# A change to a kernel

A Trainium2 kernel in raw Bass. Each change is traced through the code before it is run; then its result is given, and at the end why.

## The inputs

From the reference program:

~~~python
D_MODEL = 1024
BATCH = 1
SEQ = 256
DEPTH = 2
M_HEADS = 4
M_HEAD_DIM = 128
M_WIDTH = M_HEADS * M_HEAD_DIM
M_CONV = 4
M_CHUNK = 128
M_INIT = -1e30
ROPE_DIM = 64
ROPE_THETA = 10000.0
S_HEADS = 8
S_HEAD_DIM = ROPE_DIM
S_WIDTH = S_HEADS * S_HEAD_DIM
S_KV_RANK = 256
IDX_HEADS = 4
IDX_DIM = ROPE_DIM
IDX_TOPK_MAX = 256
S_QBLOCK = 64
DA_HEADS = 4
DA_HEAD_DIM = ROPE_DIM
DA_V_DIM = 2 * DA_HEAD_DIM
DA_WIDTH = DA_HEADS * DA_V_DIM
DA_QBLOCK = 128
N_BRANCH = 3
BRANCH_WIDTH = 512
FF_DIM = ((8 * D_MODEL + 3 * 256 - 1) // (3 * 256)) * 256
EPS = 1e-6
_SEG_SIZES = (
    2 * M_WIDTH,
    M_WIDTH,
    M_WIDTH,
    2 * M_HEADS,
    S_WIDTH,
    S_KV_RANK,
    IDX_HEADS * IDX_DIM,
    IDX_DIM,
    IDX_HEADS,
    2 * DA_HEADS * DA_HEAD_DIM,
    2 * DA_HEADS * DA_HEAD_DIM,
    DA_WIDTH,
    N_BRANCH * D_MODEL,
)
IN_COLS = sum(_SEG_SIZES)
RET_HEADS = 4
RET_QK_DIM = D_MODEL // RET_HEADS
RET_V_DIM = 2 * RET_QK_DIM
RET_V_TOTAL = RET_HEADS * RET_V_DIM
def setup_inputs(seed=0):
    out = dict(first_inputs(seed))
    for name, value in second_inputs(seed + 1).items():
        if name != "x":
            out[name + "_2"] = value
    return out
def setup_inputs(seed=0):
    import zlib
    import numpy as np
    out = dict(_drawn_inputs(seed))
    spreads = {}
    factors = {'b_gate': 2.691,
     'dsa_kv_norm_g': 3.349,
     'dsa_q_norm_g': 3.19,
     'dsa_k_norm_g': 8.0,
     'norm_ffn0_2': 3.4,
     'norm_final_2': 22.844,
     'norm_mix0_2': 4.488,
     'norm_mix1_2': 8.0,
     'norm_ffn1_2': 64.0}
    for name, (base, spread) in spreads.items():
        noise = np.random.default_rng([zlib.crc32(name.encode()), seed]).standard_normal(out[name].shape)
        drawn = base * np.exp(spread * noise) if base else spread * noise
        out[name] = __import__('jax').numpy.asarray(drawn.astype(out[name].dtype))
    for name, factor in factors.items():
        out[name] = (out[name] * factor).astype(out[name].dtype)
    return out
~~~

## The kernel

This version passes the check below. Parts that the changes do not touch are left out, as marked.

~~~python
import math
from contextlib import ExitStack
import numpy as np
import concourse.bass as bass
from concourse import mybir
F32 = mybir.dt.float32
F32R = mybir.dt.float32r
I32 = mybir.dt.int32
ALU = mybir.AluOpType
ACT = mybir.ActivationFunctionType
AX = mybir.AxisListType
P = 128
D = 1024
KT = D // P
SEQ = 256
TT = SEQ // P
DEPTH = 2
# ... lines 18 to 27 left out
C_QK, C_V, C_O, C_IF = 0, 1024, 1536, 2048
C_SQ, C_CKV, C_IQ, C_IK, C_IW, C_DQ, C_DK, C_DV, C_G = 2056, 2568, 2824, 3080, 3144, 3148, 3660, 4172, 4684
IN_COLS = 7756
FF1 = 2816
RH = 4
D_FF = 3584
NE = 8
UNIT = 2048
RING = 6
# ... lines 37 to 43 stand in the diff
PARAMS = 6
GROUPS = D_FF // HALF
EXPERT_SPLIT = NE * 6 * GROUPS
ZW = IN_COLS - C_O + 4
ZF = TT * ZW
# ... lines 49 to 62 left out
class Signal:
    def __init__(self, name, sem):
        self.name, self.sem = name, sem
        self.marked, self.seen = 0, {}
    def tick(self, n=1):
        self.marked += n
        return n
class Engine:
    def __init__(self, eng, name, points):
        self.eng, self.name = eng, name
        self.points, self.at_point = points, {}
    def next(self, sig, n=1):
        sig.seen[self.name] = sig.seen.get(self.name, 0) + n
        return sig.seen[self.name]
    def latest(self, sig):
        return sig.marked
    def point(self, name, sig):
        i = self.at_point[name, sig.name] = self.at_point.get((name, sig.name), -1) + 1
        return self.points[name][i][sig.name]
def build(nc, a, out, token_rows, expert_rows):
    ctx = ExitStack()
    with ctx:
        def sb(name, shape, dt=F32):
            return ctx.enter_context(nc.sbuf_tensor(name, shape, dt))
        def signal(name):
            return Signal(name, ctx.enter_context(nc.semaphore(name)))
# ... lines 89 to 95 left out
        x = sb("x_resid", [P, TT, D])
# ... lines 97 to 108 left out
        fin_g = ybuf[:, K2_COLS:K2_COLS + D]
# ... lines 110 to 133 left out
        with ExitStack() as room:
            oT_high = room.enter_context(nc.sbuf_tensor("oT_high", [P, 2 * KT, SEQ], F32R))
            xs_low = oT_high[:, 0:KT, :]
            xnT_low = oT_high[:, KT:2 * KT, :]
        xs = sb("xs", [P, TT, D])
        xnT = sb("xnT", [P, KT, SEQ])
# ... lines 140 to 156 left out
        with ExitStack() as ffns:
# ... lines 158 to 160 left out
            split = fx("split", [P, SPLITS, 2, UNIT])
# ... lines 162 to 184 left out
        at_gates = 4 * (C_G - C_O)
# ... lines 186 to 191 left out
        gates_high = [overlay("gates_high0", 4 * (C_IF - C_O), [P, UNIT], F32R),
                      overlay("gates_high1", at_tile + 4 * (C_IF - C_O), [P, UNIT], F32R),
                      overlay("gates_high2", at_heads + 4 * UNIT, [P, UNIT], F32R)]
        spare_high = [overlay(f"spare_high{i}", i * at_tile + at_gates + 4 * D, [P, UNIT], F32R) for i in range(TT)]
        gate_in_high = overlay("gate_in_high", at_heads, [P, KT, SEQ], F32R)
# ... lines 197 to 203 left out
        rk = xnT
# ... lines 205 to 207 left out
        ysb = xnT[:, :, :].rearrange("p (s k) t -> p s (k t)", s=2)
        R_LOGIT, R_RANK, R_M0, R_M1, R_TMP, R_MASK, R_GATE, R_SLOT = range(8)
        zeros = table2[:, 0:D]
        def gathered(c, tt):
            return table2[:, tt * D:(tt + 1) * D] if c else xs[:, tt, :]
# ... lines 213 to 223 left out
        for_act = signal("bank_for_act")
        for_dve = signal("bank_for_dve")
        act_freed = signal("act_emptied")
        dve_freed = signal("dve_emptied")
        high_act = signal("weights_high")
        half_high = signal("half_unit_high")
        half_low = signal("half_unit_low")
        low_made = signal("weights_low")
        column_high = signal("column_unit_high")
        column_low = signal("column_unit_low")
        mix_high_made = signal("mixer_inputs_high")
        gate_in_low = signal("gate_inputs_low")
        x_low = signal("inputs_low")
        hidden_low = signal("hidden_low")
        act_step = signal("act_step")
        dve_step = signal("dve_step")
        setup_dve = signal("setup_by_dve")
        squares = signal("squares_summed")
        mean_sq = signal("mean_square")
        root = signal("root")
# ... lines 244 to 290 left out
        def place_split(m, shape):
            k, c = shape
            return [split[:, split_place(m), i, 0:k * c].rearrange("p (k c) -> p k c", k=k) for i in range(2)]
# ... lines 294 to 301 left out
                whole = [late_halves[h % HALVES][:, i * (UNIT // 2):(i + 1) * (UNIT // 2)] for i in range(2)]
            else:
                whole = [halves[:, half_place(h), i, :] for i in range(2)]
            return [w.rearrange("p (k c) -> p k c", k=KT) for w in whole] if by_column else whole
        def column_place(c):
# ... lines 307 to 317 stand in the diff
        z_v, z_o = (C_V, 512), (C_O, 512)
        z_if_sq, z_ckv, z_index, z_dq, z_dk, z_dv = [(C_IF + 440 * i, min(440, C_G - C_IF - 440 * i)) for i in range(6)]
        def score_bank(j):
            return (0, P, range(j, 8, 2)) if j < 2 else (1, SEQ, range(j // 4 * 4 + j % 2, j // 4 * 4 + 4, 2))
        groups1 = [(512 * i, 512) for i in range(5)] + [(2560, 256)]
# ... lines 323 to 335 left out
        def _(eng):
# ... lines 337 to 346 left out
            place_free = {}
# ... lines 348 to 371 left out
                    unit_read.append((half_low, h + 1))
                eng.wait_ge(half_low.sem, h + 1)
                return place_half(h, by_column)
            def take_column(shape):
# ... lines 376 to 383 stand in the diff
                eng.wait_ge(column_low.sem, c + 1)
                whole = (column_place(c)[:, 0:k * width], ring_low[:, n % RING, 0:k * width])
                return [v.rearrange("p (k c) -> p k c", k=k) for v in whole]
            def half_done(ins=None, sig=None):
                if ins is not None:
                    ins.then_inc(used.sem, used.tick())
                half_read.append((sig or used, (sig or used).marked))
# ... lines 391 to 393 left out
            def fill(pool):
                i = turn.get(pool, 0)
# ... lines 396 to 399 left out
            def hand(ins, b, who):
                sig, banks = (for_act, act_banks) if who == "act" else (for_dve, dve_banks)
                ins.then_inc(sig.sem, sig.tick())
                banks.append(b)
                last[b] = [(act_freed if who == "act" else dve_freed, sig.marked)]
# ... lines 405 to 407 left out
            def mm(o, l, r, first, final, **kw):
                return nc.tensor.matmul(o, l, r, start=first, stop=final, **kw)
            def point(name):
                points.setdefault(name, []).append(
                    {act_freed.name: for_act.marked, dve_freed.name: for_dve.marked})
            def read(ins, units):
                if ins is not None:
                    ins.then_inc(used.sem, used.tick())
                    unit_read.extend([(used, used.marked)] * units)
            def read_by(sig, units):
                unit_read.extend([(sig, sig.marked)] * units)
            def columns_done(sig, units):
                read_by(sig, units)
                column_read.extend([(sig, sig.marked)] * units)
            def split_done(sig, units):
                split_read.extend([(sig, sig.marked)] * units)
            def mm3(o, l, r, first, final):
                mm(o, l(0), r(0), first, False)
# ... lines 426 to 438 left out
            def norm_transposes(late=False, idle=(0, 0)):
# ... lines 440 to 444 left out
                for kp in range(4):
                    if late and kp % 2 == 0:
                        eng.wait_ge(dve_freed.sem, half_added[kp // 2])
# ... lines 448 to 450 left out
            def give_low(b):
                last[b].append((x_low, x_low.marked + x_low.tick()))
# ... lines 453 to 458 left out
            def input_split():
# ... lines 460 to 464 left out
                inputs_at[0] = x_low.marked - 3
            def turn_residual(h):
                eng.wait_ge(dve_freed.sem, half_added[h])
                turn_input(x, (2 * h, 2 * h + 1), HIGH if h else ALL)
                if h == 0:
                    inputs_at[0] = x_low.marked - 1
# ... lines 471 to 475 left out
            def feature_split(who):
# ... lines 477 to 486 left out
                half_done(sig=for_act if who == "act" else for_dve)
            def chunk_split(who):
# ... lines 489 to 498 left out
                half_done(sig=for_act)
            def to_x_split(lhs, ntile, ready, name="out"):
# ... lines 501 to 512 left out
                for h in range(2):
# ... lines 514 to 523 left out
                    half_added[h] = for_dve.marked
                half_done(sig=for_dve)
# ... lines 526 to 529 left out
            def xnT_wait():
                point("xnT")
                eng.wait_ge(act_freed.sem, pe.point("xnT", act_freed))
                eng.wait_ge(dve_freed.sem, pe.point("xnT", dve_freed))
            def xn_tile(k, tt):
                return xnT[:, k, tt * P:(tt + 1) * P]
            def chunk_tiles(n, bias=None):
                views = [take((4, n)), take((4, n))]
                for tt in range(TT):
                    b = fill(ALL)
                    if bias is not None:
                        mm(bank[b][:, 0:n], bias_row[:, bias:bias + 1].broadcast_to([P, P]), bias_parts[:, 0:n], True, False)
                    for k in range(KT):
                        ins = mm(bank[b][:, 0:n], xn_tile(k, tt), views[k // 4][:, k % 4, :],
                                 k == 0 and bias is None, k == KT - 1)
                    hand(ins, b, "act")
                    if tt == TT - 1:
                        read_by(for_act, 2)
                    yield
            def chunk(n):
                for _ in chunk_tiles(n):
# ... lines 551 to 553 left out
            def gate_part(i, k):
                return xnT_low[:, k, :] if i else gate_in_high[:, k, :]
            def split_chunk(n, part, bias=None):
                b = [fill(ALL) for _ in range(TT)]
                for u in range(2):
                    if bias is not None and u == 0:
                        for tt in range(TT):
                            mm(bank[b[tt]][:, 0:n], bias_row[:, bias:bias + 1].broadcast_to([P, P]), bias_parts[:, 0:n],
                               True, False)
                    w = take_column((4, n))
                    ins = []
                    for tt in range(TT):
                        c = slice(tt * P, (tt + 1) * P)
                        for k in range(4 * u, 4 * u + 4):
                            ins.append(mm3(bank[b[tt]][:, 0:n], lambda i: part(i, k)[:, c], lambda i: w[i][:, k % 4, :],
                                           k == 0 and bias is None, k == KT - 1))
                    if u == 0:
                        ins[-1].then_inc(used.sem, used.tick())
                        columns_done(used, 1)
                    else:
                        hand(ins[3], b[0], "act")
                        hand(ins[7], b[1], "act")
                        columns_done(for_act, 1)
                    yield
            def split_feature_major(who):
# ... lines 579 to 587 left out
                columns_done(for_act, 2)
            def feature_major(who, tiles=4):
                views = [take((4, 512)), take((4, 512))]
                for fp in range(2):
                    b = fill(ALL)
                    for f in range(2):
                        for k in range(KT):
                            c = (2 * fp + f) * P
                            ins = mm(bank[b][:, f * SEQ:(f + 1) * SEQ], views[k // 4][:, k % 4, c:c + P],
                                     xnT[:, k, :], k == 0, k == KT - 1)
                    hand(ins, b, who)
                read_by(for_act if who == "act" else for_dve, 2)
# ... lines 600 to 606 left out
            def gate_or_up(n, who, big=None, between=None, after_unit=None):
                b = [fill(LOW), fill(LOW)]
                shape = (4, 512) if n == 512 else (8, 256)
                for first in range(0, KT, shape[0]):
                    w = take_split(shape)
                    def body(tt):
                        c = slice(tt * P, (tt + 1) * P)
                        ins = []
                        for k in range(first, first + shape[0]):
                            input_ready(k)
                            ins.append(mm3(bank[b[tt]][:, 0:n], lambda i: parts[:, i, k, c],
                                           lambda i: w[i][:, k - first, :], k == 0, k == KT - 1))
                        return ins
                    if big is not None and inputs_at[0]:
                        eng.wait_ge(x_low.sem, inputs_at[0] + (first + shape[0]) // 2 - 1)
                        if first + shape[0] == KT:
                            inputs_at[0] = 0
                    if between is not None and first == 0:
                        body(1)
                        between()
# ... lines 627 to 629 left out
                    if first + shape[0] < KT:
# ... lines 631 to 636 left out
                split_done(for_act if who == "act" else for_dve, 1)
                point("gate" if who == "act" else "up")
            def turn_hidden(n, big=None, pool=LOW):
                eng.wait_ge(dve_freed.sem, pe.point("up", dve_freed))
# ... lines 641 to 648 left out
                for tt in (1, 0):
                    last[b[tt]].append((hidden_low, hidden_low.marked + hidden_low.tick()))
                    low_banks.append(b[tt])
            def turn_first(n, big=None):
                turn_hidden(n, big, HIGH)
                hidden_at[0] = hidden_low.marked
            def down_split(n, first, ends, big=None, units=(0, 1)):
                eng.wait_ge(hidden_low.sem, hidden_at[0])
                for u in units[:n // 256]:
                    w = take_split((2, 1024))
                    def body(tt):
                        c = slice(tt * P, (tt + 1) * P)
                        return [mm3(bank[4 + 2 * tt + h][:, :], lambda i: hidden(i, ends)[:, f, c],
                                    lambda i: w[i][:, f % 2, h * HALF:(h + 1) * HALF],
                                    first and f == 0, ends and f == n // P - 1)
# ... lines 664 to 668 left out
                if ends and n // 256 - 1 in units:
# ... lines 670 to 674 left out
                    split_done(for_dve if big is None else for_act, 1)
            def before_last(n, n_last, big=None):
# ... lines 677 to 679 left out
                hidden_at[0] = hidden_low.marked
            def ffn(groups):
                for i, (_, n) in enumerate(groups):
                    if i > 1:
                        turn_hidden(groups[i - 1][1])
                        hidden_at[0] = hidden_low.marked
                    gate_or_up(n, "act", between=None if i else lambda: turn_residual(1),
# ... lines 687 to 702 left out
            def layer(li):
# ... lines 704 to 709 left out
                def columns(z_chunk, name=None, split=False):
                    if split:
                        for _ in split_chunk(z_chunk[1], mix_part):
                            pass
                    else:
                        chunk(z_chunk[1])
                    if name:
                        point(name)
# ... lines 718 to 724 stand in the diff
                        pass
                columns(z_ckv, "ckv", True)
                columns(z_index, "index", True)
                eng.wait_ge(kvn_dve.sem, pe.next(kvn_dve))
                transposes(lambda i: yb[:, i % 2, (i // 2) * P:(i // 2 + 1) * P], 4, "dve")
                point("ckvT")
                columns(z_if_sq, "sq", True)
                eng.wait_ge(dve_freed.sem, pe.point("ckvT", dve_freed))
# ... lines 733 to 740 left out
                read_by(for_act, 1)
# ... lines 742 to 780 left out
                def turn_branch(parts=False):
                    for half in range(2):
                        transposes(lambda i: yb[:, i % 2, (2 * half + i // 2) * P:(2 * half + i // 2 + 1) * P], 4,
                                   "act")
                        if parts:
                            point("branch part")
                            give_low(last_bank[0])
                    point("branch")
# ... lines 789 to 791 left out
                def branch(br):
                    eng.wait_ge(act_freed.sem, pe.point("branch", act_freed))
                    views = [take((2, 1024)), take((2, 1024))]
                    for h in range(2):
                        for tt in range(TT):
                            if br == 2 and (h, tt) == (1, 1):
                                turn_merged(0)
                            b = fill(ALL)
                            for k in range(4):
                                ins = mm(bank[b][:, :], yT[:, br, k, tt * P:(tt + 1) * P],
                                         views[k // 2][:, k % 2, h * HALF:(h + 1) * HALF], k == 0, k == 3)
                            hand(ins, b, "dve")
                    read_by(for_dve, 2)
                def split_branch():
                    eng.wait_ge(act_freed.sem, pe.point("branch", act_freed))
                    eng.wait_ge(x_low.sem, x_low.marked)
                    w = [take_column((2, 1024)) for _ in range(2)]
                    for h in range(2):
                        for tt in range(TT):
                            b = fill(ALL)
                            for k in range(4):
                                ins = mm3(bank[b][:, :], lambda i: y1_part[i][:, k, tt * P:(tt + 1) * P],
# ... lines 814 to 819 stand in the diff
                head_scores(0)
                columns(z_dk, "dk")
                columns(z_dv, "dv")
                def turn_probs(j):
                    eng.wait_ge(prob_act.sem, 12 * li + j + 1)
# ... lines 825 to 832 stand in the diff
                    if j < 5:
# ... lines 834 to 841 stand in the diff
                    for i, h in enumerate(hs):
                        for s in range(tt + 1):
                            c = (i * (tt + 1) + s) * P
                            ins = mm(bank[bo][:, h * HD:(h + 1) * HD], pT[:, j % 2, c:c + P],
                                     kv[:, s, HALF + h * HD:HALF + (h + 1) * HD], s == 0, s == tt)
                    if j in (1, 5):
                        hand(ins, bo, "dve")
                next(between, None)
                point("dsa")
                mlstm_weights()
# ... lines 852 to 865 stand in the diff
                steps = [(0, 0), (1, 0), (1, 1)]
                def turn_diff(tt, jj):
                    eng.wait_ge(diff_dve.sem, pe.next(diff_dve))
                    transposes(lambda i: pbuf[:, 2 * (tt + jj), i * P:(i + 1) * P], 4, "act")
                    point("pT")
                turn_diff(*steps[0])
                next(between)
                next(between, None)
                half_free.append((for_act, for_act.marked))
                eng.wait_ge(act_freed.sem, pe.point("dv", act_freed))
# ... lines 876 to 888 left out
                branch(0)
                half_free.append((for_dve, for_dve.marked))
                eng.wait_ge(yb_dve.sem, pe.next(yb_dve))
                turn_branch()
                branch(2)
                half_free.append((mrg_dve, 2 * li + 2))
                merged_at = x_low.marked - 1
                def merged_ready(k):
                    if k == 1:
                        turn_merged(1)
                        half_free.append((for_act, for_act.marked))
# ... lines 900 to 925 left out
            def mlstm_values():
                eng.wait_ge(act_freed.sem, pe.point("v", act_freed))
                for h in range(4):
                    eng.wait_ge(dve_freed.sem, pe.point("weights", dve_freed))
# ... lines 930 to 956 left out
            for h in range(RH):
                eng.wait_ge(dve_freed.sem, pe.point("ret_w", dve_freed))
# ... lines 959 to 976 left out
            o_at = x_low.marked - 2 * (RH - 1) + 1
# ... lines 978 to 1014 left out
            eng.wait_ge(dve_freed.sem, pe.point("slots", dve_freed))
# ... lines 1016 to 1062 left out
            def combine(big, ends=False):
# ... lines 1064 to 1070 left out
                with eng.If(big):
                    for out in outs:
                        product(1, out, first=True, final=False)
                        product(0, out, first=False, final=True).then_inc(for_dve.sem, 1)
                with eng.Else():
                    for out in outs:
                        hand(product(0, out, first=True, final=True), out[0], "dve")
# ... lines 1078 to 1083 left out
            inputs_at[0] = x_low.marked - 3
            for e in range(NE):
                for i in range(GROUPS):
# ... lines 1087 to 1093 left out
                    elif i:
                        down_split(HALF, i == 1, False, big)
                        turn_hidden(HALF, big)
                        hidden_at[0] = hidden_low.marked
# ... lines 1098 to 1109 left out
                if e + 1 < NE:
                    inputs_at[0] = x_low.marked - 3
            combine(big_before, True)
        @block.scalar
        def _(eng):
# ... lines 1115 to 1119 left out
            def take():
                eng.wait_ge(for_act.sem, act.next(for_act))
# ... lines 1122 to 1140 left out
            def square(order):
                for tt, h in order:
                    if points_x[0]:
                        eng.wait_ge(dve_freed.sem, act.point("x", dve_freed))
# ... lines 1145 to 1172 left out
            def column_highs(count):
                for _ in range(count):
                    c = nth_column[0]
                    nth_column[0] += 1
                    n, size = unit_of_column[c]
                    eng.wait_ge(loaded[n % RING].sem, 16 * (n // RING + 1))
                    for sig, value in column_free[c]:
                        eng.wait_ge(sig.sem, value)
                    A(column_place(c)[:, 0:size], ring[:, n % RING, 0:size],
                      ACT.Copy).then_inc(column_high.sem, column_high.tick())
# ... lines 1183 to 1185 left out
            def norm(gain, evacuate=None, order=BY_TILE):
# ... lines 1187 to 1189 left out
                if evacuate is None:
                    evac_features(gain, xnT, (0, 2))
# ... lines 1192 to 1194 left out
            def expert_high(units, first=dense_splits):
                for _ in range(units):
# ... lines 1197 to 1199 left out
                    if m - SPLITS >= first:
                        sig, value = split_read[m - SPLITS]
                        eng.wait_ge(sig.sem, value)
                    A(split[:, split_place(m), 0, :], ring[:, n % RING, :],
# ... lines 1204 to 1213 left out
            def ffn_act(groups, gain, first):
# ... lines 1215 to 1217 left out
                def highs_to(count):
                    count = first + min(count, total)
                    expert_high(max(0, count - nth_split[0]), first)
# ... lines 1221 to 1235 left out
                assert nth_split[0] == first + total
# ... lines 1237 to 1263 left out
            def layer(li):
                norm(G_MIX + 8 * li, order=BY_TILE[2:] + BY_TILE[:2] if li else BY_TILE)
                eng.wait_ge(act_freed.sem, act.point("xnT", act_freed))
                eng.wait_ge(dve_freed.sem, act.point("xnT", dve_freed))
                for i in range(2):
                    A(mix_high[i][:, :, :], xnT[:, 4 * i:4 * i + 4, :], ACT.Copy).then_inc(mix_high_made.sem, mix_high_made.tick())
                column_highs(2)
                for c in range(4):
                    copy(cpad[:, 2 * c:2 * c + 2, 3:SEQ + 3], view=lambda b: b[:, :].rearrange("p (f t) -> p f t", f=2))
                    if c in (1, 3):
                        column_highs(2)
                def z_evac(col, n, func=ACT.Copy):
                    for tt in range(TT):
                        b = take()
# ... lines 1278 to 1284 stand in the diff
                    roots(o, i)
                def turned_heads(first):
                    for w in (first, first + 1):
                        for half in range(2):
                            copy(hT4[:, w, 2 * half:2 * half + 2, :].rearrange("p f t -> p (f t)"))
                def exps(highs_at=None):
                    for j in range(6):
                        if j == highs_at:
                            column_highs(1)
                        tt, ns, hs = score_bank(j)
                        eng.wait_ge(score_dve.sem, act.next(score_dve))
                        for i, h in enumerate(hs):
                            h += 8 * tt
                            s = pbuf[:, j, i * ns:(i + 1) * ns]
                            ins = A(s, s, ACT.Exp, bias=nmax[:, h:h + 1], accum_out=psum_row[:, 0, h:h + 1])
                        ins.then_inc(prob_act.sem, prob_act.tick())
                z_evac(*z_ckv)
                column_highs(2)
# ... lines 1303 to 1320 left out
                A(f, f, ACT.Ln, bias=1.0).then_inc(logf_act.sem, logf_act.tick())
                roots(hsum[:, 2, kB:kY], hsum[:, 1, kB:kY])
                for tt in range(TT):
                    copy(v_ext[:, tt, :, 0:M_DH], view=lambda b: b[:, :].rearrange("p (h d) -> p h d", h=4))
                z_evac(*z_o, ACT.Sigmoid)
                turned_heads(0)
                z_evac(*z_dq)
                exps()
# ... lines 1329 to 1352 stand in the diff
                    eng.wait_ge(dve_freed.sem, act.point("exponents", dve_freed))
# ... lines 1354 to 1365 stand in the diff
                column_highs(1)
                def last_gates(tts, i):
                    for tt in tts:
                        b = take()
                        A(zc(tt, gate_column(2) + i * HALF, HALF), b[:, :],
# ... lines 1371 to 1437 left out
            first = layer_splits * DEPTH
            expert_high(1, first)
# ... lines 1440 to 1442 left out
            expert_high(1, first)
            ffn_act(groups2, G_FFN0, first)
# ... lines 1445 to 1450 left out
            for c in range(4):
                half_highs(2)
                eng.wait_ge(dve_freed.sem, act.point("conv2 B", dve_freed))
# ... lines 1454 to 1462 left out
            evac_features(G_FFN1, xnT, (0, 2))
# ... lines 1464 to 1475 left out
        def _(eng):
# ... lines 1477 to 1479 left out
            def take():
                eng.wait_ge(for_dve.sem, dve.next(for_dve))
# ... lines 1482 to 1486 left out
            def emptied(ins):
                ins.then_inc(dve_freed.sem, dve_freed.tick())
                eng.wait_ge(dve_freed.sem, dve.latest(dve_freed))
# ... lines 1490 to 1496 left out
            def norm_inverse():
                eng.wait_ge(squares.sem, dve.next(squares))
                then(V.tensor_tensor(xsum[:, 0, :], xhalf[:, 0, :], xhalf[:, 1, :], ALU.add))
                mean_squares(xsum[:, 1, :], xsum[:, 0, :], D)
# ... lines 1501 to 1503 left out
            def evac_features(gain):
                for kp in (1, 3):
                    b = take()
                    for j in range(2):
                        k = 2 * kp + j
                        o, i = xnT[:, k, :], b[:, j * SEQ:(j + 1) * SEQ]
# ... lines 1510 to 1513 left out
                    ins.then_inc(dve_freed.sem, dve_freed.tick())
# ... lines 1515 to 1521 left out
            def lows(gain, dst=parts, pairs=range(4)):
                for kp in pairs:
# ... lines 1524 to 1526 left out
                    for j in range(2):
                        k = 2 * kp + j
                        ins = V.scalar_tensor_tensor(dst[:, 1, k, :], b[:, j * SEQ:(j + 1) * SEQ],
                                                     gcol[:, gain + k:gain + k + 1], dst[:, 0, k, :].bitcast(F32),
                                                     ALU.mult, ALU.subtract)
                    ins.then_inc(x_low.sem, 1)
            def weights_low(units):
                for _ in range(units):
# ... lines 1535 to 1537 left out
                    V.tensor_tensor(split[:, split_place(m), 1, :], ring[:, n % RING, :],
                                    split[:, split_place(m), 0, :].bitcast(F32),
                                    ALU.subtract).then_inc(low_made.sem, low_made.tick())
            nth_half = [0]
            def half_lows(count):
                for _ in range(count):
# ... lines 1544 to 1548 left out
                    V.tensor_tensor(low, half_of(n, j, by_column), high.bitcast(F32),
                                    ALU.subtract).then_inc(half_low.sem, half_low.tick())
# ... lines 1551 to 1554 left out
            def turned_low(kp):
# ... lines 1556 to 1559 left out
                V.tensor_tensor(low, b[:, :], high.bitcast(F32), ALU.subtract).then_inc(x_low.sem, 1)
            def add_to_x(order=BY_TILE):
                for tt, h in order:
# ... lines 1563 to 1565 left out
                    ins.then_inc(dve_freed.sem, dve_freed.tick())
                eng.wait_ge(dve_freed.sem, dve.latest(dve_freed))
# ... lines 1568 to 1572 left out
            def hidden_product(n, normed=True):
                eng.wait_ge(act_freed.sem, dve.point("gate", act_freed))
                for tt in (1, 0):
# ... lines 1576 to 1581 left out
                    ins.then_inc(dve_freed.sem, dve_freed.tick())
            def hidden_lows(n, late):
                eng.wait_ge(act_freed.sem, dve.point("turned", act_freed))
                for tt in (1, 0):
# ... lines 1586 to 1588 left out
                    V.tensor_tensor(low, b[:, 0:n].rearrange("p (f t) -> p f t", t=P), high.bitcast(F32),
                                    ALU.subtract).then_inc(hidden_low.sem, 1)
# ... lines 1591 to 1658 left out
            def setup():
# ... lines 1660 to 1675 left out
                V.tensor_tensor(low, bstage[32:32 + DEPTH * 6, :], low.bitcast(F32),
                                ALU.subtract).then_inc(bias_made.sem, bias_made.tick())
                eng.wait_ge(lam_act.sem, dve.next(lam_act))
                for li in range(DEPTH):
                    lam_init = 0.8 - 0.6 * math.exp(-0.3 * li)
                    then(V.tensor_tensor(lam[:, 2, li:li + 1], lam[:, 1, 2 * li + 1:2 * li + 2], lam[:, 1, 2 * li:2 * li + 1],
                                         ALU.subtract))
                    then(V.tensor_scalar(lam[:, 3, li:li + 1], lam[:, 2, li:li + 1], lam_init, None, ALU.subtract))
# ... lines 1684 to 1694 left out
            def mlstm_scans():
# ... lines 1696 to 1698 left out
                then(V.scalar_tensor_tensor(f, f, 0.0, rowf[:, ROW_LOG, :], ALU.min, ALU.subtract))
                then(V.tensor_tensor_scan(total, one, f, 0.0, ALU.mult, ALU.add))
                then(V.tensor_tensor(key, i, total, ALU.subtract))
                then(V.tensor_tensor_scan(cm, one, key, NEG, ALU.mult, ALU.max))
                then(V.scalar_tensor_tensor(rowf[:, ROW_FLOOR, :], total, -1.0, cm, ALU.mult, ALU.subtract))
# ... lines 1704 to 1706 left out
            def column_lows(count):
                for _ in range(count):
                    c = nth_column[0]
                    nth_column[0] += 1
                    n, size = unit_of_column[c]
                    eng.wait_ge(column_high.sem, c + 1)
                    V.tensor_tensor(ring_low[:, n % RING, 0:size], ring[:, n % RING, 0:size],
                                    column_place(c)[:, 0:size].bitcast(F32),
                                    ALU.subtract).then_inc(column_low.sem, column_low.tick())
            def mix_lows():
                for i in range(2):
                    eng.wait_ge(mix_high_made.sem, dve.next(mix_high_made))
                    V.tensor_tensor(xs_low[:, 4 * i:4 * i + 4, :], xnT[:, 4 * i:4 * i + 4, :], mix_high[i][:, :, :].bitcast(F32),
                                    ALU.subtract)
            def convolve(li):
                for f in range(KT):
                    if f == 4:
                        column_lows(2)
                    if f == 6:
                        column_lows(2)
# ... lines 1727 to 1746 left out
            def mlstm_weights():
                b = take()
                V.tensor_copy(floor[:, 0:5:4, :],
                              b[:, 0:16].rearrange("p (a c) -> p a c", a=2)).then_inc(dve_freed.sem, dve_freed.tick())
                for h in range(M_HEADS):
# ... lines 1752 to 1754 left out
                    ins.then_inc(dve_freed.sem, dve_freed.tick())
# ... lines 1756 to 1759 left out
                    ins.then_inc(dve_freed.sem, dve_freed.tick())
            def mlstm_values():
                eng.wait_ge(floor_act.sem, dve.next(floor_act))
                for h in range(M_HEADS):
# ... lines 1764 to 1768 left out
                    then(V.tensor_scalar(d, nd[:, :, 128], -1.0, None, ALU.mult))
                    then(V.tensor_tensor(d, nd[:, :, 128], d, ALU.max))
                    then(V.tensor_tensor(d, d, fl, ALU.max))
                    then(V.reciprocal(r, d))
                    for tt in range(TT):
# ... lines 1774 to 1779 stand in the diff
                    ins = V.tensor_tensor(yb[:, tt, :], yb[:, tt, :], zc(tt, C_O, HALF), ALU.mult)
                ins.then_inc(yb_dve.sem, yb_dve.tick())
            def top_keys():
                for tt in range(TT):
                    n, o = (P, 0) if tt == 0 else (SEQ, P)
# ... lines 1785 to 1807 left out
                    then(V.tensor_scalar(m, m, 1.0, -NEG, ALU.subtract, ALU.mult))
# ... lines 1809 to 1822 left out
            def layer(li):
# ... lines 1824 to 1828 left out
                column_lows(2)
# ... lines 1830 to 1840 left out
                def rope_from_z(col, i):
                    for tt in range(TT):
                        c = kA + 25 * tt + 8 * i
                        rope(zc(tt, col, 512), 8, tt, hsum[:, 3, c:c + 8], qk_gain[:, (0, 2, 3)[i], li, :],
                             done=rope_dve if tt else None)
# ... lines 1846 to 1853 left out
                column_lows(2)
# ... lines 1855 to 1860 left out
                ins.then_inc(dve_freed.sem, dve_freed.tick())
# ... lines 1862 to 1873 left out
                rope_from_z(C_SQ, 0)
# ... lines 1875 to 1886 left out
                eng.wait_ge(act_freed.sem, dve.point("dq", act_freed))
                z_sums(((1, (C_DQ, 8, HD)),))
                eng.wait_ge(act_freed.sem, dve.point("dk", act_freed))
                z_sums(((2, (C_DK, 8, HD)),))
# ... lines 1891 to 1907 stand in the diff
                    ins.then_inc(dve_freed.sem, dve_freed.tick())
                def merge(br, first):
                    eng.wait_ge(act_freed.sem, dve.point("gates", act_freed))
                    for h in range(2):
                        for tt in range(TT):
                            if br == 2 and (h, tt) == (1, 1):
# ... lines 1914 to 1916 left out
                            g = zc(tt, gate_column(br) + h * HALF, HALF)
                            m = xs[:, tt, h * HALF:(h + 1) * HALF]
                            if first:
                                emptied(V.tensor_tensor(m, b[:, :], g, ALU.mult))
                            else:
                                t = tmp[:, 2 * (tt % 2) + h, :]
                                emptied(V.tensor_tensor(t, b[:, :], g, ALU.mult))
                                ins = V.tensor_tensor(m, m, t, ALU.add)
                                if br == 0:
# ... lines 1926 to 1932 stand in the diff
                    b = bank[low_banks[nth_low[0]]]
# ... lines 1934 to 1946 stand in the diff
                for n in range(8):
                    tt, h = n // 4, n % 4
                    ns = SEQ if tt else P
                    j = 2 * (1 + h // 2) if tt else 0
# ... lines 1951 to 1958 left out
                    if n == 3:
                        column_lows(1)
                for tt in range(TT):
                    b = take()
                    V.tensor_copy(yb[:, tt, :], b[:, :]).then_inc(dve_freed.sem, dve_freed.tick())
                eng.wait_ge(dve_freed.sem, dve.latest(dve_freed))
# ... lines 1965 to 1989 left out
            for i in range(8):
# ... lines 1991 to 2001 left out
                V.tensor_tensor(o[:, f, :], u[0], u[1], ALU.subtract)
# ... lines 2003 to 2006 left out
            for h in range(RH):
# ... lines 2008 to 2010 left out
                ins.then_inc(dve_freed.sem, dve_freed.tick())
# ... lines 2012 to 2022 left out
            def o_lows(h):
                for fp in (2 * h, 2 * h + 1):
# ... lines 2025 to 2028 left out
                    V.tensor_tensor(oT_low[:, f, :].rearrange("p f t -> p (f t)"), b[:, :],
                                    oT_high[:, f, :].rearrange("p f t -> p (f t)").bitcast(F32),
                                    ALU.subtract).then_inc(x_low.sem, 1)
# ... lines 2032 to 2060 left out
            for c in range(4):
                pair = slice(2 * c, 2 * c + 2)
                b = take()
                V.tensor_tensor(cC[:, pair, :], b[:, :].rearrange("p (f t) -> p f t", f=2), cC[:, pair, :],
                                ALU.mult).then_inc(dve_freed.sem, dve_freed.tick())
                eng.wait_ge(dve_freed.sem, dve.latest(dve_freed))
                half_lows(2)
                eng.wait_ge(y_high.sem, c + 1)
                V.tensor_tensor(yparts[:, 1, pair, :], cC[:, pair, :], yparts[:, 0, pair, :].bitcast(F32),
                                ALU.subtract).then_inc(y_low.sem, y_low.tick())
# ... lines 2071 to 2100 left out
            then(V.tensor_tensor(rt2[:, 2, :], rt2[:, 1, :], rt2[:, 0, :], ALU.subtract))
# ... lines 2102 to 2140 left out
        def _(eng):
# ... lines 2142 to 2144 left out
            for _ in range(RH):
                eng.wait_ge(dve_freed.sem, pool.point("ret_w", dve_freed))
# ... lines 2147 to 2165 left out
        def _(eng):
# ... lines 2167 to 2170 left out
            def parameters():
# ... lines 2172 to 2177 left out
                assert params.marked == 16 * PARAMS
# ... lines 2179 to 2197 left out
            def rows_of(w, count, first=0):
                for r in range(first, first + count):
# ... lines 2200 to 2214 left out
            for li in range(DEPTH):
                w_in = a["w_in"][li]
                def gates(branch):
                    for i in range(2):
                        columns(w_in, C_G + (2 * branch + i) * HALF)
                def branch(br):
                    rows_of(a["w_branch"][li, br], 2)
# ... lines 2222 to 2230 left out
                gates(1)
                branch(1)
                gates(0)
                gates(2)
                branch(0)
                branch(2)
# ... lines 2237 to 2248 left out
            for col in (D, 2 * D, 0):
# ... lines 2250 to 2281 left out
    for tt in range(TT):
# ... lines 2283 to 2311 left out
def kernel(**inputs):
    import concourse.bacc as bacc
    from concourse.bass_utils import run_bass_kernel_spmd
# ... lines 2315 to 2324 left out
    w = arrays["moe_w_down_2"].reshape(NE, 2 * GROUPS, 2, P, D).transpose(0, 1, 3, 2, 4)
# ... lines 2326 to 2328 left out
    out = nc.dram_tensor("out", (1, SEQ, D), F32, kind="ExternalOutput").ap()
    token_rows = nc.dram_tensor("token_rows", (NE * SEQ, D), F32, kind="Internal").ap()
    expert_rows = nc.dram_tensor("expert_rows", ((NE - 1) * SEQ + 1, D), F32, kind="Internal").ap()
# ... lines 2332 to 2334 left out
~~~

## The check

Each version is built for the chip and then run in the instruction-level simulator with its race detector on. The run must end, and the outputs must be finite and agree with the reference within bounds. A version can fail by a data race, a semaphore race, a deadlock, NaN or inf, wrong values, a read of memory that it has not written, or a refusal by the build. The simulator fills memory that was never written with NaN and refuses most reads of bytes that still belong to an earlier tile.

## Change 1, to the kernel above

~~~diff
--- before.py
+++ after.py
@@ -37,7 +37,7 @@
 SPLITS = 4
 HALVES = 4
 LAYER_HALVES = DEPTH * KT
-LAYER_COLUMNS = 22
+LAYER_COLUMNS = 20
 RET_HALVES = 8 * 2 + 8 * 4 + 2 * KT
 OUT_HALVES = LAYER_HALVES + RET_HALVES + 12 * 2
 EARLY = 4
@@ -307,11 +307,11 @@
             i = c % LAYER_COLUMNS
             if i < 8:
                 return columns_high[i % 4]
-            if i < 14:
+            if i < 12 or i in (14, 15):
                 return spare_high[i % 2]
-            return gates_high[2 if i == 20 else 0 if i == 21 else i % 2]
+            return gates_high[2 if i == 18 else 0 if i == 19 else i % 2]
         def gate_column(br):
-            return C_G + (1, 0, 2)[br] * D
+            return C_G + br // 2 * 2 * D
         def group_units(i, groups):
             up = (2 if groups[i][1] == HALF else 1) if i < len(groups) else 0
             return up, groups[i - 1][1] // 256 if i else 0
@@ -376,8 +376,8 @@
                 n, c = issued[0], len(unit_of_column)
                 issued[0] += 1
                 i = c % LAYER_COLUMNS
-                before = {8: [c - 1], 14: [], 15: [], 20: [], 21: [c - 3]}.get(
-                    i, [c - 4] if 4 <= i < 8 else [c - 2] if i > 8 else [])
+                before = {8: [c - 1], 10: [c - 2], 11: [c - 2], 19: [c - 3]}.get(
+                    i, [c - 4] if 4 <= i < 8 or 14 <= i < 18 else [])
                 column_free.append([column_read[j] for j in before] + place_free.pop(i, []))
                 k, width = shape
                 unit_of_column.append((n, k * width))
@@ -718,7 +718,8 @@
                 def gate_tiles(branch):
                     for i in range(2):
                         b = 6 * li + 2 * branch + i
-                        yield from split_chunk(512, gate_part, bias=b)
+                        yield from (chunk_tiles(512, bias=b) if (branch, i) == (1, 0) else
+                                    split_chunk(512, gate_part, bias=b))
                     point("gates")
                 def gates(branch):
                     for _ in gate_tiles(branch):
@@ -814,6 +815,7 @@
                                           lambda i: w[k // 2][i][:, k % 2, h * HALF:(h + 1) * HALF], k == 0, k == 3)
                             hand(ins, b, "dve")
                     columns_done(for_dve, 2)
+                    point("split branch")
                 columns(z_o, "o")
                 turn_heads(lambda tt, c: zc(tt, C_SQ + c, P), lambda tt, c: kv[:, tt, c:c + P])
                 columns(z_dq, "dq")
@@ -825,8 +827,9 @@
                     transposes(lambda i: pbuf[:, j, i * P:(i + 1) * P], 4, "act")
                     point("pT")
                 eng.wait_ge(bias_made.sem, 1)
+                gates_ready = pe.next(gate_in_low)
                 between = gate_tiles(1)
-                gates_ready = pe.next(gate_in_low)
+                next(between)
                 turn_probs(0)
                 for j in range(6):
                     tt, _, hs = score_bank(j)
@@ -834,8 +837,10 @@
                         turn_probs(j + 1)
                     if j == 2:
                         eng.wait_ge(gate_in_low.sem, gates_ready)
-                    if j > 1:
+                    if j != 1 and j < 4:
                         next(between)
+                    if j == 0:
+                        point("first gates")
                     if j in (0, 2):
                         bo = fill(ALL)
                     eng.wait_ge(act_freed.sem, pe.point("pT", act_freed))
@@ -852,14 +857,14 @@
                 eng.wait_ge(dve_freed.sem, pe.point("dsa", dve_freed))
                 turn_branch(True)
                 turn_heads(lambda tt, c: zc(tt, C_DQ + c, P), lambda tt, c: zc(tt, C_DK + c, P))
-                place_free[14] = place_free[15] = [(for_act, for_act.marked)]
+                place_free[12] = place_free[13] = [(for_act, for_act.marked)]
                 split_branch()
                 mlstm_values()
                 gates(0)
                 eng.wait_ge(yb_dve.sem, pe.next(yb_dve))
                 turn_branch()
                 head_scores(2)
-                place_free[20] = [(for_dve, for_dve.marked)]
+                place_free[18] = [(for_dve, for_dve.marked)]
                 between = gate_tiles(2)
                 for _ in range(3):
                     next(between)
@@ -1278,7 +1283,8 @@
                         A(zc(tt, col, n), b[:, 0:n], func).then_inc(act_freed.sem, act_freed.tick())
                 def gates(branch):
                     for i in range(2):
-                        column_highs(2)
+                        if i == 1:
+                            column_highs(2)
                         z_evac(gate_column(branch) + i * HALF, HALF, ACT.Sigmoid)
                 def head_roots(lo, hi):
                     o, i = (hsum[:, r, kA:kB].rearrange("p (t c) -> p t c", t=TT)[:, :, lo:hi] for r in (2, 1))
@@ -1329,24 +1335,24 @@
                 A(gate_in_high[:, :, :], xnT[:, :, :], ACT.Copy).then_inc(mix_high_made.sem, mix_high_made.tick())
                 z_evac(*z_dk)
                 head_roots(8, 24)
-                column_highs(2)
                 z_evac(*z_dv)
                 tile = iter([(0, 0), (1, 0), (0, 1), (1, 1)])
                 def gate_tile():
                     tt, i = next(tile)
                     b = take()
                     A(zc(tt, gate_column(1) + i * HALF, HALF), b[:, :], ACT.Sigmoid).then_inc(act_freed.sem, act_freed.tick())
+                gate_tile()
                 for j in range(6):
                     copy(pT[:, j % 2, :])
+                    if j == 1:
+                        column_highs(2)
+                        gate_tile()
                     if j == 3:
                         column_highs(1)
                     if j == 4:
                         gate_tile()
                         gate_tile()
                         column_highs(1)
-                gate_tile()
-                gate_tile()
-                column_highs(1)
                 eng.wait_ge(dve_freed.sem, act.point("floor", dve_freed))
                 A(floor[:, 1, :], floor[:, 0, :], ACT.Exp).then_inc(floor_act.sem, floor_act.tick())
                 for h in range(M_HEADS):
@@ -1354,12 +1360,12 @@
                     for s, c in enumerate((slice(0, SEQ), slice(SEQ, 384))):
                         ins = A(pbuf[:, h, c], pbuf[:, h, c], ACT.Exp, bias=floor[:, 4, 4 * s + h:4 * s + h + 1])
                     ins.then_inc(decay_act.sem, decay_act.tick())
-                column_highs(1)
                 for half in range(2):
                     copy(y1_part[0][:, 2 * half:2 * half + 2, :].rearrange("p f t -> p (f t)"))
                 turned_heads(2)
-                column_highs(2)
+                column_highs(4)
                 roots(hsum[:, 2, kY:kY + 8], hsum[:, 1, kY:kY + 8])
+                eng.wait_ge(dve_freed.sem, act.point("split branch", dve_freed))
                 gates(0)
                 evac_features(G_MN + 4 * li, yT[:, 0, :, :], (0, 1))
                 exps(highs_at=3)
@@ -1774,6 +1780,7 @@
                         ins = V.tensor_scalar(yb[:, tt, h * P:(h + 1) * P], nd[:, tt, 0:128], r[:, tt:tt + 1], None,
                                               ALU.mult)
                     emptied(ins)
+                column_lows(2)
                 then(out_norm())
                 eng.wait_ge(act_freed.sem, dve.point("o", act_freed))
                 for tt in range(TT):
@@ -1891,17 +1898,17 @@
                 mean_squares(z_heads(1, 8, 24), z_heads(0, 8, 24), HD)
                 z_inverse(8, 24)
                 rope_from_z(C_DQ, 1)
-                column_lows(1)
+                rope_from_z(C_DK, 2)
+                column_lows(2)
                 eng.wait_ge(mix_high_made.sem, dve.next(mix_high_made))
-                eng.wait_ge(act_freed.sem, dve.point("dv", act_freed))
+                eng.wait_ge(for_act.sem, dve.point("first gates", act_freed))
                 V.tensor_tensor(xnT_low, xnT[:, :, :], gate_in_high[:, :, :].bitcast(F32),
                                 ALU.subtract).then_inc(gate_in_low.sem, gate_in_low.tick())
-                column_lows(1)
-                rope_from_z(C_DK, 2)
-                column_lows(2)
                 eng.wait_ge(prob_act.sem, 12 * li + 6)
                 then(V.reciprocal(psum_row[:, 1, :], psum_row[:, 0, :]))
                 for tt in range(TT):
+                    if tt == 1:
+                        column_lows(2)
                     b = take()
                     ins = V.tensor_tensor(heads(yb[:, tt, :], 8), heads(b[:, :], 8), bc(psum_row[:, 1, 8 * tt:8 * tt + 8], HD),
                                           ALU.mult)
@@ -1926,7 +1933,6 @@
                                     then(ins)
                                 elif tt == TT - 1:
                                     ins.then_inc(mrg_dve.sem, mrg_dve.tick())
-                column_lows(1)
                 mlstm_weights()
                 for half in range(2):
                     eng.wait_ge(act_freed.sem, dve.point("branch part", act_freed))
@@ -1934,13 +1940,13 @@
                     nth_low[0] += 1
                     high, low = (y[:, 2 * half:2 * half + 2, :].rearrange("p f t -> p (f t)") for y in y1_part)
                     V.tensor_tensor(low, b[:, :], high.bitcast(F32), ALU.subtract).then_inc(x_low.sem, 1)
-                column_lows(2)
+                column_lows(1)
                 merge(1, True)
                 column_lows(1)
                 mlstm_values()
-                column_lows(3)
+                column_lows(2)
                 scores(lambda tt: const[:, K_DIAG:K_DIAG + P] if tt == 0 else causal2)
-                column_lows(2)
+                column_lows(1)
                 eng.wait_ge(prob_act.sem, 12 * li + 12)
                 then(V.reciprocal(psum_row[:, 1, :], psum_row[:, 0, :]))
                 then(V.tensor_scalar(psum_row[:, 2, :], psum_row[:, 1, :], lam[:, 3, li:li + 1], None, ALU.mult))
~~~

### Trace

1. Hunks in order.
 - `LAYER_COLUMNS` goes 22 to 20.
 - `column_place` sends 8..11, 14, 15 to `spare_high`, 12, 13, 16, 17 to `gates_high[i % 2]`, 18 to `gates_high[2]`, 19 to `gates_high[0]`.
 - `gate_column` gives branches 0 and 1 offset 0, branch 2 offset 2D.
 - `before` gets new predecessors.
 - The first chunk of gate branch 1 uses `chunk_tiles`.
 - The tensor queue gains points "split branch" and "first gates", and gate tiles move earlier.
 - `place_free` keys become 12, 13, 18.
 - Scalar queue: highs and gate tiles move, and a wait on "split branch" is added.
 - Vector queue: lows move, `rope_from_z(C_DK, 2)` moves up, and the "dv" wait becomes a `for_act` wait.

2. Does 20 match the columns taken? The early part takes 8. Gate branch 1 now takes one split chunk (8, 9), `split_branch` takes 10, 11, gates(0) takes 12..15, gates(2) takes 16..19. Total 20.
 - Scalar highs after the first 8: 2 at j=1, 1 at j=3, 1 at j=4, then 4, then 2 in `gates(0)`, 1 in `exps(highs_at=3)`, 1 after it. That is 12.
 - Vector lows: 2 before `gate_in_low`, 2 at tt=1, 1 and 1 around `merge(1)`, 2 in `mlstm_values`, 2 before `scores`, 1 after, 1 at n=3. That is 12. The old lists give 14 each, so the counts agree.

3. Are the high places free when rewritten?
 - Column 8 waits for 7. Column 9 has no entry, but it is issued behind 8 on the same scalar queue, whose wait already covers reader 7.
 - 10 and 11 wait for 8 and 9, the earlier holders of the two spare places. 14 and 15 wait `c - 4`, i.e. 10 and 11.
 - 12 and 13 wait for `for_act` after the DQ/DK `turn_heads`. `gates_high[0]` spans z columns 2048 to 4096, which reach into DK. The transposes are the last readers and DV starts at 4172.
 - 16 and 17 wait for 12 and 13. 18 uses the wait recorded after `head_scores(2)`. 19 waits `c - 3`, which is 16, the last holder of place 0.

4. Does a gate store overwrite a live spare place? The spares cover gate offsets D to 3D. Branches 1 and 0 store in 0 to D, outside them. Branch 2 stores at 2D to 3D, and its tiles come after the tensor queue's `for_act` marks for gates(0), whose matmuls read 14 and 15. The vector read for their low parts is upstream of those matmuls.

5. Branch 0 now lands on branch 1's gates. Can it overwrite before `merge(1, True)` reads them? The scalar queue runs `eng.wait_ge(dve_freed.sem, act.point("split branch", dve_freed))` before `gates(0)`. The point holds `for_dve.marked` after all four branch hands. Each merge multiply reads `g` and goes through `emptied`, which increments `dve_freed`. The fourth multiply therefore precedes the store.

6. Could that wait make a cycle? `merge(1)` needs "gates" (already stored), the branch banks, and before them low 12. High 12 needs only the turned heads. `split_branch` needs lows 10, 11 and the two y1 lows, all before the merge. Highs 14, 15 need `for_dve` from tensor matmuls, which need no merge. The chain ends.

7. Interleave of the score loop. Tensor hands to scalar: tile (0,0); probs 0; probs 1; tile (1,0) at j=0; probs 2; probs 3; split unit 0 at j=2 (no hand); probs 4; split unit 1 at j=3, two hands; probs 5 at j=4. Scalar takes: gate tile, pT 0, pT 1, gate tile, pT 2, 3, 4, two gate tiles, pT 5. The orders are identical, and the iterator gives (0,0), (1,0), (0,1), (1,1), matching. The final `next(between, None)` records "gates".

8. Is the in-place low of `xnT` ordered? `xnT_low` sits in the closed `room`, apparently over `xnT`. The plain chunk reads full `xnT` in both tiles. The vector queue waits `for_act.sem` at "first gates"; the point stores `for_act.marked` under the name `act_freed`, so that is the tensor's own mark after tile (1,0). The Trainium skill says matmuls complete in program order (TensorE: Matmul & The Clock Gate), so DK, DV and both gate tiles have finished reading. The scalar copy into `gate_in_high` is covered by `mix_high_made`. The tensor queue waits `gates_ready` at j=2 before its first split unit.

9. Cycle test there. Lows 8, 9 need the highs at scalar j=1, which need probs 0 and 1; the tensor queue issues both before its `gate_in_low` wait. High 10 at scalar j=3 needs unit 0 read at tensor j=2, before probs 4. High 11 at j=4 needs unit 1, handed at j=3. Vector tile 0 is emptied before the tt=1 lows.
 Banks, with s the first: tile s0, probs s1, s2, tile s3, output s4, probs s5, s6, split s7 and s0, output s1, probs s2, s3. The next fill is s4, emptied before those lows.

10. Does the plain chunk accumulate correctly? With a bias, the bias matmul starts the group and k=0 has `start` false; k=7 stops it. Each of the two tiles does this in its own bank. `bias_made` is waited for before the first `next`. Both units are released on `for_act` at tt=1. Load order is unchanged, so ring slots still match, and `unit_of_column` carries the real unit number.

11. Late lows. `mlstm_values` runs `column_lows(2)` for 14, 15 after its head loop and before `out_norm`; the scalar queue makes those highs before the `roots` that need the norm.
 Lows 16, 17 need highs inside `gates(0)` at i=1, whose place wait is for 12, 13, read in its first chunk. Low 18 comes after `scores`, so `exps` can reach j=3. Could n=3 block on 19? By then the vector queue has waited `prob_act` at 12li+12, all exps are done, and high 19 needs only 16 read, which the tensor queue does before `turn_diff`. No cycle.

12. `rope_from_z(C_DK, 2)` follows the "dk" wait and `z_inverse(8, 24)`, still after the DQ rope. The "dv" data is waited for by the tensor queue itself. The overlay lines at 186 to 203 are partly left out, so whether anything live covers offset 0 of the gates during the earlier tile (0,0) store cannot be read. The printed overlays there do not reach it.

13. No printed line yields a fault. The riskiest new access is the branch 0 gate store over branch 1's gates, closed by the "split branch" wait; next is the in-place low of `xnT`, closed by "first gates". The forecast is a pass, with residual risk in hidden overlays and waits.

Verdict before the run: it passes the check (chance of passing: 80 in 100).

### Result

The version passed the check. It also gave the right result on a Trainium2 chip.

## Why change 1 passed

A near version read memory that it had not written, or went out of bounds:

~~~text
RuntimeError: Attempt to read data for sbuf tensor xnT (id: 44) accessed memory that's potentially conflicting with
  - oT_high (line 135, 
~~~

From that version to this one:

~~~diff
--- before.py
+++ after.py
@@ -233,4 +233,5 @@
         column_low = signal("column_unit_low")
         mix_high_made = signal("mixer_inputs_high")
+        gate_in_low = signal("gate_inputs_low")
         x_low = signal("inputs_low")
         hidden_low = signal("hidden_low")
@@ -827,4 +828,5 @@
                     point("pT")
                 eng.wait_ge(bias_made.sem, 1)
+                gates_ready = pe.next(gate_in_low)
                 between = gate_tiles(1)
                 next(between)
@@ -834,6 +836,10 @@
                     if j < 5:
                         turn_probs(j + 1)
-                    if j < 4:
-                        next(between, None)
+                    if j == 2:
+                        eng.wait_ge(gate_in_low.sem, gates_ready)
+                    if j != 1 and j < 4:
+                        next(between)
+                    if j == 0:
+                        point("first gates")
                     if j in (0, 2):
                         bo = fill(ALL)
@@ -846,4 +852,5 @@
                     if j in (1, 5):
                         hand(ins, bo, "dve")
+                next(between, None)
                 point("dsa")
                 mlstm_weights()
@@ -1341,7 +1348,7 @@
                         column_highs(2)
                         gate_tile()
-                    if j == 2:
+                    if j == 3:
                         column_highs(1)
-                    if j == 3:
+                    if j == 4:
                         gate_tile()
                         gate_tile()
@@ -1893,7 +1900,9 @@
                 rope_from_z(C_DQ, 1)
                 rope_from_z(C_DK, 2)
+                column_lows(2)
                 eng.wait_ge(mix_high_made.sem, dve.next(mix_high_made))
-                V.tensor_tensor(xnT_low, xnT[:, :, :], gate_in_high[:, :, :].bitcast(F32), ALU.subtract)
-                column_lows(2)
+                eng.wait_ge(for_act.sem, dve.point("first gates", act_freed))
+                V.tensor_tensor(xnT_low, xnT[:, :, :], gate_in_high[:, :, :].bitcast(F32),
+                                ALU.subtract).then_inc(gate_in_low.sem, gate_in_low.tick())
                 eng.wait_ge(prob_act.sem, 12 * li + 6)
                 then(V.reciprocal(psum_row[:, 1, :], psum_row[:, 0, :]))
~~~

Gate branch 1 now starts with `chunk_tiles`, which reads full-precision `xnT`, while the vector queue writes the rounding remainder to `xnT_low`, in `oT_high`, over the same bytes. The danger is that write landing before both plain tiles are done. Tensor records `point("first gates")` after tile (1,0), and vector runs `eng.wait_ge(for_act.sem, dve.point("first gates", act_freed))` before subtracting. The marks ride on matmuls, which the Trainium skill (TensorE: Matmul & The Clock Gate) says complete in program order, so DK, DV and both plain tiles have read `xnT`. In the other direction, `gate_in_low` holds tensor at j=2 until the low part exists.

The near version waited only for `mix_high_made` and then overwrote. `mix_high_made` says the scalar copy is done, not that tensor is finished. The message is a read of `xnT` that meets `oT_high`. The reader is likely a plain gate matmul or a late DV one, since the message printed does not name the instruction. The deciding rule, one owner of the bytes at a time, comes from the message; the order that satisfies it comes from the code. Before the change all gate chunks were split ones and vector waited for "dv", so no plain reader remained.

The trace in hindsight. Step 8 decided it: it found the in-place write and closed it with "first gates" and `gates_ready`. Recounts agree: 8 + 12 columns, 14 late columns before the change, and the take order of step 7. The near version's message confirms the overlap in step 8's "apparently over `xnT`". Step 12 left the hidden overlays open; the passing run met no fault from them, and the chip run gave the right result. Step 13 ranked the branch 0 gate store above the `xnT` write; no run printed tests that store without its wait.

To carry over. When a full-precision reader is put back in front of an in-place low-part write, check that the writer waits for that reader's last matmul as well as for the copy of the high part, and that users of the low part wait for the write.
